# A change to a kernel

A Trainium2 kernel in Tile. Each change is traced through the code before it is run; then its result is given, and at the end why.

## The inputs

From the reference program:

~~~python
D_MODEL = 2048
BATCH = 1
SEQ = 256
DEPTH = 2
GRID_W = 64
CTX_LEN = 256
HEAD_DIM = 128
N_Q_HEADS = 8
N_KV_HEADS = 2
Q_PER_KV = N_Q_HEADS // N_KV_HEADS
ATTN_W = N_Q_HEADS * HEAD_DIM
KV_W = N_KV_HEADS * HEAD_DIM
Q_BLOCK = 128
ATTN_SCALE = HEAD_DIM ** -0.5
ROPE_THETA = 10000.0
AXIS_DIM = HEAD_DIM // 2
N_FREQ = AXIS_DIM // 2
CONV_CH = 1024
CONV_WIDTH = 31
CHUNK = 128
SGU_W = D_MODEL
SGU_GROUPS = 8
SGU_GW = SGU_W // SGU_GROUPS
EV_SPLITS = [KV_W, 2 * KV_W, 2 * KV_W + ATTN_W, 2 * KV_W + 2 * ATTN_W,
             2 * KV_W + 2 * ATTN_W + 2 * CONV_CH]
EV_IN = 2 * KV_W + 2 * ATTN_W + 3 * CONV_CH
EV_MIX = ATTN_W + CONV_CH
OD_IN = 3 * SGU_W
N_EVEN = (DEPTH + 1) // 2
N_ODD = DEPTH // 2
EPS = 1e-6
kernel_name = "hybrid_gqa_conformer_sgu_prefix_block"
_first_inputs = setup_inputs
_narrow_inputs = setup_inputs
~~~

The reference program's inputs, by name, type and shape:

~~~text
x: float32 [1, 256, 2048]
c: float32 [1, 2048]
ctx: float32 [1, 256, 2048]
c_ctx: float32 [2048]
ada_w: float32 [2, 2048, 6144]
ada_b: float32 [2, 6144]
norm_g: float32 [2, 2048]
ev_w_in: float32 [1, 2048, 5632]
ev_q_norm: float32 [1, 128]
ev_k_norm: float32 [1, 128]
ev_dw_w: float32 [1, 31, 1024]
ev_dw_b: float32 [1, 1024]
ev_ln_g: float32 [1, 1024]
ev_ln_b: float32 [1, 1024]
ev_w_out: float32 [1, 2048, 2048]
od_w_in: float32 [1, 2048, 6144]
od_ln_g: float32 [1, 2048]
od_ln_b: float32 [1, 2048]
od_ws: float32 [1, 8, 128, 128]
od_bs: float32 [1, 8, 128]
od_w_out: float32 [1, 2048, 2048]
final_g: float32 [2048]
~~~

## The kernel

This version passes the check below. Parts that the changes do not touch are left out, as marked.

~~~python
# ... lines 1 to 3 stand in the diff
import concourse.tile as tile
from concourse import mybir
from concourse.masks import make_identity
from concourse._compat import with_exitstack
F32 = mybir.dt.float32
F32R = mybir.dt.float32r
AF = mybir.ActivationFunctionType
ALU = mybir.AluOpType
AX = mybir.AxisListType
D = 2048
NKB = 16
T = 256
# ... lines 16 to 21 left out
SMALL = {}
_off = 0
for _n, _w in (
    ("ada_b", 96), ("norm_g", 32), ("dw_w", 8 * CW), ("dw_b", 8), ("ln_g", 8), ("ln_b", 8),
    ("od_ln_g", 16), ("od_ln_b", 16), ("final_g", 16), ("cos", 128), ("sin", 128),
):
# ... lines 28 to 43 stand in the diff
    tc: tile.TileContext,
    xT_d: bass.AP,
    cT_d: bass.AP,
    rows_d: bass.AP,
# ... lines 48 to 54 stand in the diff
    w_uz: bass.AP,
    w_out1: bass.AP,
    wsT_d: bass.AP,
    out_d: bass.AP,
):
# ... lines 60 to 70 stand in the diff
    nc.sync.dma_start(rows, rows_d)
    ccol = con.tile([128, NKB, 32], F32, name="ccol")
    nc.gpsimd.memset(ccol, 0.0)
# ... lines 74 to 79 stand in the diff
        o, tot = SMALL[n]
        return small[:, o + i : o + i + (tot if w is None else w)]
    ident = con.tile([128, 128], F32, name="ident")
    make_identity(nc, ident)
    onesD = con.tile([128, 32], F32, name="onesD")
    nc.vector.memset(onesD, 1.0 / D)
    onesC = con.tile([128, 32], F32, name="onesC")
# ... lines 87 to 89 left out
    epsc = con.tile([128, 1], F32, name="epsc")
    nc.vector.memset(epsc, EPS)
    rowh = con.tile([10, 128], F32R, name="rowh")
    rowl = con.tile([10, 128], F32R, name="rowl")
    nc.vector.tensor_copy(rowh, rows)
# ... lines 95 to 103 stand in the diff
        nc.vector.memset(q4[32 * g : 32 * g + 1, :], 1.0)
    def colsum(p, ones, src, n, tot):
        g = n % 4
        nc.tensor.matmul(p[32 * g : 32 * g + 32, :T], ones, src, start=n < 4, stop=n >= tot - 4, tile_position=(0, 32 * g))
    def colsum_all(p):
        r = tmp.tile([128, T], F32, tag="adar", name="csum", bufs=1)
        nc.scalar.copy(r, p[:, :T])
# ... lines 111 to 116 stand in the diff
    xh = [s8(f"xT{i}") for i in range(2)]
    def load_x():
        for i in range(2):
            nc.sync.dma_start(xh[i], xT_d[:, i * 8 : (i + 1) * 8, :])
    def xb(kb):
        return xh[kb // 8][:, kb % 8, :]
    modv = [con.tile([128, 3, NKB], F32, name=f"modv{i}") for i in range(2)]
    modc = con.tile([128, 2, NKB], F32, name="modc")
    class Job:
# ... lines 126 to 131 stand in the diff
        for u in range(NKB // nk):
            jb = Job()
# ... lines 134 to 141 stand in the diff
                for a in range(nk):
                    kb = u * nk + a
                    for g in range(4):
                        nc.tensor.matmul(st8["p"][32 * g : 32 * g + 32, :w], ccol[:, kb, :],
                                         jb.raw[:, a, g * w : (g + 1) * w], start=kb == 0, stop=kb == NKB - 1,
                                         tile_position=(0, 32 * g))
                if u == NKB // nk - 1:
                    ada_fin(l, c0, cw, st8["p"])
            jb.load, jb.split, jb.mm = load, lambda: None, mm
            js.append(jb)
        return js
    def ada_fin(l, c0, cw, p):
        w = cw // 4
# ... lines 155 to 161 stand in the diff
        for i in range(2 if l == 0 and kind < 2 else 1):
            dst = (modc if i else modv[l])[:, kind, k0 : k0 + 4 * nb].rearrange("p (g b) -> p g b", b=nb)
            src = pt[:, : nb * 128].rearrange("p (b g x) -> p g b x", g=4, x=32)[:, :, :, i]
            ab = sm("ada_b", l * 48 + c0 // 128, 4 * nb).rearrange("p (g b) -> p g b", b=nb)
            nc.vector.tensor_tensor(out=dst, in0=src, in1=ab, op=ALU.add)
# ... lines 167 to 181 stand in the diff
            eng.tensor_tensor(out=jb.lo.rearrange("p a b -> p (a b)"), in0=jb.raw, in1=hv.bitcast(F32),
# ... lines 183 to 209 stand in the diff
        for n, kp in enumerate(kps):
            def mmf(jb, kp=kp, n=n):
                if n == 0:
                    for i in range(len(hs)):
                        accs[i] = bank("acc")
                for i, (h, ch) in enumerate(hs):
                    for kt in range(2):
                        hh, hl = h(kp * 2 + kt)
                        sl = slice(ch * 128, ch * 128 + 128)
                        s0 = n == 0 and kt == 0
                        s1 = n == len(kps) - 1 and kt == 1
                        nc.tensor.matmul(accs[i], hh[:, sl], jb.hi[:, kt, :], start=s0, stop=False)
                        nc.tensor.matmul(accs[i], hh[:, sl], jb.lo[:, kt, :], start=False, stop=False)
                        nc.tensor.matmul(accs[i], hl[:, sl], jb.hi[:, kt, :], start=False, stop=s1)
                if n == len(kps) - 1:
                    for i in range(len(hs)):
                        post(i, accs[i])
            jobs.append(w_job(src_f(kp), 512, mmf))
    def hook(fn):
        jb = Job()
        jb.kind = "H"
        jb.load = jb.split = lambda: None
        jb.mm = fn
        return jb
    def rms_rB(src_half, name):
        pr = bank("rms")
        for i in range(2):
            sq = s8("sq")
            nc.scalar.activation(sq, src_half[i], AF.Square)
            for k in range(8):
                colsum(pr, onesD, sq[:, k, :], i * 8 + k, 16)
        pr = colsum_all(pr)
# ... lines 242 to 267 stand in the diff
        st["rx"] = rms_rB(xh, "rB0")
    def load_ctx():
        st["cx"] = [s8(f"cT{i}") for i in range(2)]
        for i in range(2):
            nc.sync.dma_start(st["cx"][i], cT_d[:, i * 8 : (i + 1) * 8, :])
# ... lines 273 to 291 stand in the diff
            out.append(x)
            want = (i + 1) * len(b) // len(a)
            out.extend(b[n:want])
# ... lines 295 to 338 stand in the diff
            cv[f"p{i // 2}"] = bank("conv")
        p = cv[f"p{i // 2}"]
        for n in range(t0, t1):
            t = TAPS[n]
            w = sm("dw_w", i * CW + t, 1)
# ... lines 344 to 346 left out
            if n == 0:
                nc.vector.tensor_scalar(out=o, in0=y, scalar1=w, scalar2=sm("dw_b", i, 1), op0=ALU.mult, op1=ALU.add)
            else:
                nc.vector.scalar_tensor_tensor(out=o, in0=y, scalar=w, in1=o, op0=ALU.mult, op1=ALU.add)
# ... lines 351 to 389 stand in the diff
            def post_a(a, i=i, da=da):
                part(da, a, g)
            def post_b(a, i=i, da=da, db=db):
                part(db, a, g)
                if last:
                    cv["g"] = gaT
                    nc.scalar.activation(db, db, AF.Sigmoid)
                    nc.vector.tensor_tensor(out=da, in0=da, in1=db, op=ALU.mult)
# ... lines 398 to 407 stand in the diff
    knb = con.tile([128, 128], F32, name="knb")
    pb = bank("knb_p")
    bcast(pb[:, :128], 1)
    nc.scalar.copy(knb, pb[:, :128])
    rtab = {}
    for nm, g in (("q", qnb), ("k", knb)):
        tt = con.tile([128, 2, 4, 64], F32, name=f"rt_{nm}")
        rtab[nm] = tt
        for c in range(2):
            co, si = sm("cos", c * 64, 64), sm("sin", c * 64, 64)
            for n, (gg, cs) in enumerate(((0, co), (1, si), (0, si), (1, co))):
                nc.vector.tensor_tensor(out=tt[:, c, n, :], in0=g[:, gg * 64 : gg * 64 + 64], in1=cs, op=ALU.mult)
    def rope(dst, src, nm, c, nh):
        def tb(n):
            return rtab[nm][:, c, n : n + 1, :].broadcast_to([128, nh, 64])
# ... lines 423 to 435 stand in the diff
            junk = tmp.tile([128, 128], F32, tag="sqj", name="sqj", bufs=1)
            nc.scalar.activation(junk, src[:, h * 128 : (h + 1) * 128], AF.Square, scale=HD ** -0.5,
                                 accum_out=ssq[:, h : h + 1])
        rsqrt(ssq, ssq)
        if mul is not None:
            nc.vector.tensor_scalar(out=ssq, in0=ssq, scalar1=mul, scalar2=None, op0=ALU.mult)
        return ssq
# ... lines 443 to 453 stand in the diff
            rope(kr, s3, "k", i, 2)
        else:
            nc.vector.tensor_tensor(out=kr, in0=s3, in1=knb.unsqueeze(1).broadcast_to([128, 2, 128]), op=ALU.mult)
        pt = bank("ktp")
        for h in range(2):
            nc.tensor.transpose(pt[:, h * 128 : (h + 1) * 128], kr[:, h, :], ident)
        nc.scalar.copy(at["kT"][:, :, i * 128 : (i + 1) * 128], pt[:, :256].rearrange("p (h k) -> p h k", h=2))
    def rope_q(i, cg):
        if "qT" not in at:
            at["qT"] = s8("qT", (NQ, T))
            at["rq"] = {}
        src = q_sb[:, i, cg * 512 : (cg + 1) * 512]
        at["rq"][i, cg] = head_rstd(src, 4, "qss", HD ** -0.5)
        qr = tmp.tile([128, 4, 128], F32, tag="P", name="qr", bufs=3)
        rope(qr, src.rearrange("p (h d) -> p h d", h=4), "q", i, 4)
        pt = bank("qtp")
        for h in range(4):
            nc.tensor.transpose(pt[:, h * 128 : (h + 1) * 128], qr[:, h, :], ident)
        nc.scalar.copy(at["qT"][:, cg * 4 : cg * 4 + 4, i * 128 : (i + 1) * 128],
                       pt.rearrange("p (h k) -> p h k", h=4))
    def attn_head(kvh, c, hq):
        h = kvh * 4 + hq
        S = bank("S")
# ... lines 477 to 482 left out
        nc.scalar.activation(P, S, AF.Exp, bias=mx[:, 1:2], scale=rq, accum_out=mx[:, 2:3])
# ... lines 484 to 486 left out
    def attn_tr(kvh, c, hq):
# ... lines 488 to 491 left out
        for kc in range(4):
            nc.tensor.transpose(pt[:, kc * 128 : (kc + 1) * 128], P[:, kc * 128 : (kc + 1) * 128], ident)
        nc.scalar.copy(at["PT"][:, :, hq, :], pt.rearrange("p (c q) -> p c q", c=4))
    def attn_pv(kvh, c):
        if "mix" not in at:
# ... lines 497 to 507 stand in the diff
        for p in range(2):
            s = slice(p * 4, p * 4 + 4)
            split_act(at["mix"][:, s, :], at["h"][0][:, s, :], at["h"][1][:, s, :])
    def attn_steps():
        out = []
        todo = [(kvh, c, hq) for kvh in range(NKV) for c in range(2) for hq in range(4)]
        for n in range(len(todo) + 2):
            if n < len(todo):
                out.append(lambda n=n: attn_head(*todo[n]))
            if n >= 2:
                out.append(lambda n=n: attn_tr(*todo[n - 2]))
                if n % 4 == 1:
                    out.append(("za", lambda n=n: attn_pv(*todo[n - 2][:2])))
        out.append(("za", attn_fin))
        return out
# ... lines 523 to 525 left out
    def out_part(w, l, h, fin, kbs, last):
        segs = []
        for cg in range(8):
            js = []
            def post(a, cg=cg):
                for b in range(2):
                    kb = 2 * cg + b
                    nc.vector.scalar_tensor_tensor(out=xb(kb), in0=a[:, b * T : (b + 1) * T],
                                                   scalar=modv[l][:, 2, kb : kb + 1], in1=xb(kb), op0=ALU.mult,
# ... lines 535 to 541 stand in the diff
    def rms_acc(key):
        def fin(cg):
            if cg == 0:
                l1[key] = bank("rms1")
# ... lines 546 to 551 stand in the diff
    def rstd_of(key, name):
        rB = tmp.tile([128, T], F32, tag="rB", name=name, bufs=2)
        rsqrt(rB, colsum_all(l1[key])[:, :T])
        return rB
    def prep1():
# ... lines 557 to 562 left out
    def h1(kb):
        a, b = l1["h"][kb // 8]
        return a[:, kb % 8, :], b[:, kb % 8, :]
    def v_part():
        js = []
        for cg in range(4):
            def post(i, a, cg=cg):
                if cg == 0:
                    l1[f"v{i}"] = s8(f"v{i}", (2048,))
                    l1[f"st{i}"] = con.tile([128, 4, 6], F32, name=f"bst{i}")
# ... lines 573 to 585 left out
    def sgu_const():
# ... lines 587 to 591 left out
        for j in range(2):
            pb = bank("bs_p")
# ... lines 594 to 601 left out
    def sgu_mixed(i):
        if i % 4 == 0:
            l1[f"m{i // 4}"] = s8(f"m{i // 4}")
        pm = bank("sgu")
# ... lines 606 to 619 left out
    def u_part():
        js = []
        for i in range(8):
            def post(a, i=i):
                ub = tmp.tile([128, 2, T], F32, tag="sg", name="ub", bufs=3)
                nc.scalar.activation(ub.rearrange("p a b -> p (a b)"), a, AF.Gelu_apprx_tanh)
# ... lines 626 to 632 stand in the diff
        for i in range(8):
            def post(a, i=i):
                if i % 4 == 0:
                    l1[f"mh{i // 4}"] = (s8("m1h", dt=F32R), s8("m1l", dt=F32R))
                zb = tmp.tile([128, 2, T], F32, tag="sg", name="zb", bufs=3)
                nc.scalar.activation(zb.rearrange("p a b -> p (a b)"), a, AF.Silu)
                s = slice((2 * i) % 8, (2 * i) % 8 + 2)
                m = l1[f"m{i // 4}"][:, s, :]
# ... lines 641 to 647 stand in the diff
        return a[:, kb % 8, :], b[:, kb % 8, :]
    def final():
        rB = rstd_of("r2", "rB2")
        for g in range(4):
# ... lines 652 to 660 stand in the diff
        jb.key = key
        return jb
    def drain(key, n=None):
        k = 0
        while side[key] and (n is None or k < n):
            s = side[key].pop(0)
# ... lines 667 to 700 stand in the diff
    deadline, n = {}, 0
    for j in plan:
        if j.kind == "H":
            if hasattr(j, "key"):
# ... lines 705 to 708 left out
    for j in plan:
# ... lines 710 to 716 left out
        while ns < len(work) and ns < p + SA:
            if id(work[ns]) in pos:
                work[ns].split()
            ns += 1
        j.mm()
        if j.kind == "W":
# ... lines 723 to 729 stand in the diff
def _rows4(w):
    k, c = w.shape
    return np.ascontiguousarray(
        w.reshape(k // 512, 4, 128, c // 256, 256).transpose(3, 0, 2, 1, 4).reshape(c // 256, k // 512, 128, 1024))
def _rows2(w):
    k, c = w.shape
    return np.ascontiguousarray(
        w.reshape(k // 256, 2, 128, c // 512, 512).transpose(3, 0, 2, 1, 4).reshape(c // 512, k // 256, 128, 1024))
def _cols(v):
    return np.ascontiguousarray(v.reshape(-1, 128).T)
def _layout(i):
# ... lines 741 to 747 left out
    w_in = a["ev_w_in"][0][:, perm]
# ... lines 749 to 754 left out
    parts = {
# ... lines 756 to 763 left out
    ccol = np.stack([a["c"][0].reshape(NKB, 128).T, a["c_ctx"].reshape(NKB, 128).T], axis=-1)
    def xt(x):
        return np.ascontiguousarray(x.T.reshape(NKB, 128, T).transpose(1, 0, 2))
    od = a["od_w_in"][0]
# ... lines 768 to 775 stand in the diff
        "wsT": np.ascontiguousarray(a["od_ws"][0].transpose(2, 0, 1)),
    }
def kernel(**inputs):
    import concourse.bacc as bacc
    from concourse.bass_utils import run_bass_kernel_spmd
    arrays = _layout(inputs)
    nc = bacc.Bacc("TRN2", target_bir_lowering=False, num_devices=1)
# ... lines 783 to 789 stand in the diff
    return np.ascontiguousarray(np.asarray(o).transpose(1, 0, 2).reshape(D, T).T)[None]
~~~

## The check

Each version is built for the chip and then run in the instruction-level simulator with its race detector on. The run must end, and the outputs must be finite and agree with the reference within bounds. A version can fail by a data race, a semaphore race, a deadlock, NaN or inf, wrong values, a read of memory that it has not written, or a refusal by the build. The simulator fills memory that was never written with NaN and refuses most reads of bytes that still belong to an earlier tile. Tile gives a tile its slot at its first write; tiles of one tag take their slots in the order in which the code first writes them, while other ready work may be reordered; a deadlock over slots is found when the kernel is built.

## Change 1, to the kernel above

~~~diff
--- before.py
+++ after.py
@@ -1,3 +1,4 @@
+import math
 from contextlib import ExitStack
 import numpy as np
 import concourse.bass as bass
@@ -28,16 +29,27 @@
     SMALL[_n] = (_off, _w)
     _off += _w
 SMALL_W = _off
-RW = 8
+RE = lambda nc: nc.vector
+BANKS = {"acc": "a", "S": "s", "conv": "m", "ada": "m"}
+BUFS = {"a": 4, "s": 1, "m": 3}
+ZG = ()
+P2 = 2
+RW = 7
 LA = 8
 SA = 3
 POOL = 4
-P0 = 66
-P1 = 104
+P0 = 60
+P1 = 116
 NG = 4
-G = 4
-XTRA = 8
-GK = NKB // G
+F0 = 0
+F1 = 16
+PACE = 1.3
+GROUPS = ((0, 2), (2, 2), (4, 4), (8, 4), (12, 4))
+G = len(GROUPS)
+XTRA = (0, 0, 0, 0)
+TSET = ((0, 4096), (0, 5120), (1, 5120))
+NCOLS = [(l, c) for l in range(2) for c in range(0, 6144, 256) if (l, c // 1024 * 1024) not in TSET]
+NOFF = {lc: 256 * n for n, lc in enumerate(NCOLS)}
 @with_exitstack
 def backbone_kernel(
     ctx: ExitStack,
@@ -48,7 +60,10 @@
     ccol_d: bass.AP,
     small_d: bass.AP,
     ada_d: bass.AP,
-    w_kvq: bass.AP,
+    adat_d: bass.AP,
+    crow_d: bass.AP,
+    w_kv: bass.AP,
+    w_q: bass.AP,
     w_gate: bass.AP,
     w_out0: bass.AP,
     w_v: bass.AP,
@@ -60,11 +75,12 @@
     nc = tc.nc
     con = ctx.enter_context(tc.tile_pool(name="con", bufs=1))
     ring = ctx.enter_context(tc.tile_pool(name="ring", bufs=3))
-    big = ctx.enter_context(tc.tile_pool(name="big", bufs=13))
+    big = ctx.enter_context(tc.tile_pool(name="big", bufs=14))
     tmp = ctx.enter_context(tc.tile_pool(name="tmp", bufs=2))
     psum = ctx.enter_context(tc.tile_pool(name="psum", bufs=8, space=bass.MemoryType.PSUM))
     def bank(name):
-        return psum.tile([128, 512], F32, tag="b", name=name)
+        tag = BANKS.get(name, "m")
+        return psum.tile([128, 512], F32, tag=tag, name=name, bufs=BUFS[tag])
     def s8(name, shape=(8, T), dt=F32):
         return big.tile([128] + list(shape), dt, tag="s8", name=name)
     rows = con.tile([10, 128], F32, name="rows")
@@ -74,6 +90,9 @@
     cin = con.tile([128, NKB, 2], F32, name="cin")
     nc.sync.dma_start(cin, ccol_d)
     nc.scalar.activation(ccol[:, :, 0:2], cin, AF.Silu)
+    crow = tmp.tile([4, 512], F32, tag="sg", name="crow", bufs=3)
+    nc.sync.dma_start(crow, crow_d)
+    nc.scalar.activation(crow, crow, AF.Silu)
     small = con.tile([128, SMALL_W], F32, name="small")
     nc.sync.dma_start(small, small_d)
     def sm(n, i=0, w=None):
@@ -95,9 +114,18 @@
     nc.vector.tensor_tensor(out=rowl, in0=rows, in1=rowh.bitcast(F32), op=ALU.subtract)
     sel = con.tile([10, 10], F32R, name="sel")
     nc.vector.tensor_copy(sel, ident[0:10, 0:10])
-    def bcast(dst, n):
-        nc.tensor.matmul(dst, sel[:, n : n + 1].broadcast_to([10, 128]), rowh, start=True, stop=False)
-        nc.tensor.matmul(dst, sel[:, n : n + 1].broadcast_to([10, 128]), rowl, start=False, stop=True)
+    def bcast(dst, n, hi=rowh, lo=rowl, k=10):
+        nc.tensor.matmul(dst, sel[0:k, n : n + 1].broadcast_to([k, 128]), hi, start=True, stop=False)
+        nc.tensor.matmul(dst, sel[0:k, n : n + 1].broadcast_to([k, 128]), lo, start=False, stop=True)
+    cb = s8("cb", (2048,))
+    crh = tmp.tile([4, 512], F32R, tag="sg", name="crh", bufs=3)
+    crl = tmp.tile([4, 512], F32R, tag="sg", name="crl", bufs=3)
+    nc.vector.tensor_copy(crh, crow)
+    nc.vector.tensor_tensor(out=crl, in0=crow, in1=crh.bitcast(F32), op=ALU.subtract)
+    for q in range(4):
+        pb = bank("cb_p")
+        bcast(pb, q, crh, crl, 4)
+        nc.scalar.copy(cb[:, q * 512 : (q + 1) * 512], pb)
     q4 = con.tile([128, 128], F32, name="q4")
     nc.vector.memset(q4, 0.0)
     for g in range(4):
@@ -111,6 +139,9 @@
         o = bank("csum_p")
         nc.tensor.matmul(o[:, :T], q4, r, start=True, stop=True)
         return o
+    wrm = con.tile([128, 1], F32, name="wrm")
+    def warm(func):
+        nc.scalar.activation(wrm, epsc, func)
     def rsqrt(dst, src):
         nc.scalar.activation(dst, src, AF.Sqrt, bias=epsc)
         nc.vector.reciprocal(dst, dst)
@@ -126,6 +157,34 @@
         raw = None
         pool = False
     def ada_jobs(l, c0, cw):
+        return adat_jobs(l, c0) if (l, c0) in TSET else adan_jobs(l, c0, cw)
+    def adat_jobs(l, c0):
+        js = []
+        n = TSET.index((l, c0))
+        res = con.tile([128, 8, 2], F32, name=f"adat{n}")
+        for t in range(8):
+            for q in range(2):
+                jb = Job()
+                jb.kind = "A"
+                def load(jb=jb, t=t, q=q):
+                    jb.raw = ring.tile([128, 1024], F32, tag="raw", name="traw", bufs=RW)
+                    nc.sync.dma_start(jb.raw, adat_d[n, t, q])
+                def mm(jb=jb, t=t, q=q):
+                    nc.vector.scalar_tensor_tensor(
+                        out=jb.raw, in0=jb.raw, scalar=1.0, in1=cb[:, q * 1024 : (q + 1) * 1024], op0=ALU.mult,
+                        op1=ALU.mult, accum_out=res[:, t, q : q + 1])
+                    if t == 7 and q == 1:
+                        kind, k0 = c0 // D, (c0 % D) // 128
+                        dst = modv[l][:, kind, k0 : k0 + 8]
+                        nc.vector.tensor_tensor(out=dst, in0=res[:, :, 0], in1=res[:, :, 1], op=ALU.add)
+                        nc.vector.tensor_tensor(out=dst, in0=dst, in1=sm("ada_b", l * 48 + c0 // 128, 8), op=ALU.add)
+                        if kind == 1:
+                            nc.vector.scalar_tensor_tensor(out=dst, in0=dst, scalar=1.0,
+                                                           in1=sm("norm_g", l * NKB + k0, 8), op0=ALU.add, op1=ALU.mult)
+                jb.load, jb.split, jb.mm = load, lambda: None, mm
+                js.append(jb)
+        return js
+    def adan_jobs(l, c0, cw):
         js = []
         nk, w = 1024 // cw, cw // 4
         st8 = {}
@@ -134,8 +193,9 @@
             jb.kind = "A"
             def load(jb=jb, u=u):
                 jb.raw = ring.tile([128, nk, cw], F32, tag="raw", name="araw", bufs=RW)
+                d0 = NOFF[l, c0 // 256 * 256] + c0 % 256
                 nc.sync.dma_start(
-                    jb.raw, ada_d[l, u * nk * 128 : (u + 1) * nk * 128, c0 : c0 + cw].rearrange("(a p) c -> p a c", p=128))
+                    jb.raw, ada_d[u * nk * 128 : (u + 1) * nk * 128, d0 : d0 + cw].rearrange("(a p) c -> p a c", p=128))
             def mm(jb=jb, u=u):
                 if u == 0:
                     st8["p"] = bank("ada")
@@ -155,7 +215,7 @@
         r = tmp.tile([128, 256], F32, tag="adar", name="adar", bufs=1)
         nc.scalar.copy(r[:, :w], p[:, :w])
         pt = bank("adat")
-        nb = w // 128
+        nb = max(1, w // 128)
         for b in range(nb):
             nc.tensor.transpose(pt[:, b * 128 : (b + 1) * 128], r[:, b * 128 : (b + 1) * 128], ident)
         kind, k0 = c0 // D, (c0 % D) // 128
@@ -167,15 +227,15 @@
             if kind == 1:
                 ng = sm("norm_g", l * NKB + k0, 4 * nb).rearrange("p (g b) -> p g b", b=nb)
                 nc.vector.scalar_tensor_tensor(out=dst, in0=dst, scalar=1.0, in1=ng, op0=ALU.add, op1=ALU.mult)
-    def w_job(src, width, mmf):
+    def w_job(src, width, mmf, tot=1024):
         jb = Job()
         jb.kind = "W"
         def load():
-            jb.raw = ring.tile([128, 1024], F32, tag="raw", name="raw", bufs=RW)
+            jb.raw = ring.tile([128, tot], F32, tag="raw", name="raw", bufs=RW)
             nc.sync.dma_start(jb.raw, src)
         def split():
-            jb.hi = ring.tile([128, 1024 // width, width], F32R, tag="whi", name="whi")
-            jb.lo = ring.tile([128, 1024 // width, width], F32R, tag="wlo", name="wlo")
+            jb.hi = ring.tile([128, tot // width, width], F32R, tag="whi", name="whi")
+            jb.lo = ring.tile([128, tot // width, width], F32R, tag="wlo", name="wlo")
             hv = jb.hi.rearrange("p a b -> p (a b)")
             nc.scalar.activation(hv, jb.raw, AF.Copy)
             eng = nc.gpsimd if jb.pool else nc.vector
@@ -183,27 +243,28 @@
                               op=ALU.subtract)
         jb.load, jb.split, jb.mm = load, split, lambda: mmf(jb)
         return jb
-    def w_rows(jobs, src_f, kbs, h, accs, first, last, post):
-        kqs = sorted({kb // 4 for kb in kbs})
-        for n, kq in enumerate(kqs):
-            def mmf(jb, kq=kq, n=n):
+    def w_rows(jobs, src, kbs, h, post):
+        accs = {}
+        parts = [(kq, [kb % 4 for kb in kbs if kb // 4 == kq]) for kq in sorted({kb // 4 for kb in kbs})]
+        for n, (kq, kts) in enumerate(parts):
+            def mmf(jb, kq=kq, n=n, kts=kts):
                 if n == 0:
                     accs["t"] = bank("acc")
                 a = accs["t"]
-                for kt in range(4):
-                    kb = kq * 4 + kt
-                    hh, hl = h(kb)
+                for kt in kts:
+                    hh, hl = h(kq * 4 + kt)
+                    k = kt - kts[0]
                     for b in range(2):
                         o = a[:, b * T : (b + 1) * T]
-                        wh, wl = jb.hi[:, kt, b * 128 : (b + 1) * 128], jb.lo[:, kt, b * 128 : (b + 1) * 128]
-                        end = n == len(kqs) - 1 and kt == 3
-                        nc.tensor.matmul(o, wh, hh, start=(n == 0 and kt == 0 and b == 0), stop=False,
+                        wh, wl = jb.hi[:, k, b * 128 : (b + 1) * 128], jb.lo[:, k, b * 128 : (b + 1) * 128]
+                        end = n == len(parts) - 1 and kt == kts[-1]
+                        nc.tensor.matmul(o, wh, hh, start=(n == 0 and kt == kts[0] and b == 0), stop=False,
                                          skip_group_check=True)
                         nc.tensor.matmul(o, wh, hl, start=False, stop=False, skip_group_check=True)
                         nc.tensor.matmul(o, wl, hh, start=False, stop=end, skip_group_check=True)
-                if n == len(kqs) - 1:
+                if n == len(parts) - 1:
                     post(a)
-            jobs.append(w_job(src_f(kq), 256, mmf))
+            jobs.append(w_job(src[kq][:, kts[0] * 256 : (kts[-1] + 1) * 256], 256, mmf, len(kts) * 256))
     def w_cols(jobs, src_f, kbs, hs, post):
         kps = sorted({kb // 2 for kb in kbs})
         accs = {}
@@ -242,26 +303,27 @@
         rB = tmp.tile([128, T], F32, tag="rB", name=name, bufs=2)
         rsqrt(rB, pr[:, :T])
         return rB
+    def split_act(src, hi, lo):
+        nc.scalar.activation(hi, src, AF.Copy)
+        nc.vector.tensor_tensor(out=lo, in0=src, in1=hi.bitcast(F32), op=ALU.subtract)
     def make_h(src_f, rB, shift, scale, hh, hl, kbs, m=8):
         for k0 in range(kbs[0], kbs[-1] + 1, 2):
             t = tmp.tile([128, 2, T], F32, tag="ht", name="ht", bufs=3)
             nc.vector.tensor_tensor(out=t, in0=src_f(k0), in1=rB.unsqueeze(1).broadcast_to([128, 2, T]), op=ALU.mult)
             for k in range(2):
                 kb = k0 + k
-                nc.scalar.activation(hh[:, kb % m, :], t[:, k, :], AF.Identity, bias=shift[:, kb : kb + 1],
-                                     scale=scale[:, kb : kb + 1])
-                nc.scalar.activation(t[:, k, :], t[:, k, :], AF.Identity, bias=shift[:, kb : kb + 1],
-                                     scale=scale[:, kb : kb + 1])
+                nc.vector.tensor_scalar(out=t[:, k, :], in0=t[:, k, :], scalar1=scale[:, kb : kb + 1],
+                                        scalar2=shift[:, kb : kb + 1], op0=ALU.mult, op1=ALU.add)
             s = slice(k0 % m, k0 % m + 2)
-            nc.vector.tensor_tensor(out=hl[:, s, :], in0=t, in1=hh[:, s, :].bitcast(F32), op=ALU.subtract)
+            split_act(t, hh[:, s, :], hl[:, s, :])
     side = {"attn": [], "conv": []}
     q_sb = s8("q_sb", (2, 1024))
-    kv_sb = s8("kv_sb", (4, 512))
-    zaT = s8("zaT")
-    zbT = s8("zbT")
+    zT = {}
     gaT = s8("gaT")
     gbT = s8("gbT")
     h0 = {}
+    at = {}
+    cv = {}
     hc = {}
     st = {}
     def stats0():
@@ -273,19 +335,24 @@
     def statsc():
         st["rc"] = rms_rB(st["cx"], "rBc")
     def prep_x(g):
-        h0[g] = s8("h0", (2, GK, T), F32R)
-        make_h(lambda k: xh[k // 8][:, k % 8 : k % 8 + 2, :], st["rx"], modv[0][:, 0], modv[0][:, 1], h0[g][:, 0],
-               h0[g][:, 1], range(g * GK, g * GK + GK), GK)
-    def prep_c(g):
-        hc[g] = s8("hc", (2, GK, T), F32R)
-        make_h(lambda k: st["cx"][k // 8][:, k % 8 : k % 8 + 2, :], st["rc"], modc[:, 0], modc[:, 1], hc[g][:, 0],
-               hc[g][:, 1], range(g * GK, g * GK + GK), GK)
+        k0, n = GROUPS[g]
+        if k0 % 4 == 0:
+            st["h"] = s8("h0", (2, 4, T), F32R)
+        h = st["h"]
+        for kb in range(k0, k0 + n):
+            h0[kb] = (h[:, 0, kb % 4, :], h[:, 1, kb % 4, :])
+        make_h(lambda k: xh[k // 8][:, k % 8 : k % 8 + 2, :], st["rx"], modv[0][:, 0], modv[0][:, 1], h[:, 0], h[:, 1],
+               range(k0, k0 + n), 4)
+    def prep_c(kq):
+        h = s8("hc", (2, 4, T), F32R)
+        for kb in range(kq * 4, kq * 4 + 4):
+            hc[kb] = (h[:, 0, kb % 4, :], h[:, 1, kb % 4, :])
+        make_h(lambda k: st["cx"][k // 8][:, k % 8 : k % 8 + 2, :], st["rc"], modc[:, 0], modc[:, 1], h[:, 0], h[:, 1],
+               range(kq * 4, kq * 4 + 4), 4)
     def hx(kb):
-        a = h0[kb // GK]
-        return a[:, 0, kb % GK, :], a[:, 1, kb % GK, :]
+        return h0[kb]
     def hcx(kb):
-        a = hc[kb // GK]
-        return a[:, 0, kb % GK, :], a[:, 1, kb % GK, :]
+        return hc[kb]
     def weave(a, b):
         out, n = [], 0
         for i, x in enumerate(a):
@@ -295,44 +362,72 @@
             n = want
         return out + b[n:]
     def ada_group(g):
-        return weave(ada_jobs(0, g * GK * 128, GK * 128), ada_jobs(0, D + g * GK * 128, GK * 128))
+        k0, n = GROUPS[g]
+        return weave(adan_jobs(0, k0 * 128, n * 128), adan_jobs(0, D + k0 * 128, n * 128))
     def part(dst, a, g):
         if g == 0:
             nc.scalar.copy(dst, a)
         else:
             nc.vector.tensor_tensor(out=dst, in0=a, in1=dst, op=ALU.add)
-    def kvq_part(g, cgs):
+    def kv_part():
+        js = []
+        accs = {}
+        for kq in range(4):
+            js.append(hook(lambda kq=kq: prep_c(kq)))
+            for cg in range(2):
+                def mmf(jb, cg=cg, kq=kq):
+                    for i, h in enumerate((hx, hcx)):
+                        if kq == 0:
+                            accs[i, cg] = bank("acc")
+                        for k in range(4):
+                            hh, hl = h(kq * 4 + k)
+                            for c in range(2):
+                                o = accs[i, cg][:, c * 256 : (c + 1) * 256]
+                                sl = slice(c * 128, c * 128 + 128)
+                                end = kq == 3 and k == 3
+                                nc.tensor.matmul(o, hh[:, sl], jb.hi[:, k, :], start=kq == 0 and k == 0 and c == 0,
+                                                 stop=False, skip_group_check=True)
+                                nc.tensor.matmul(o, hh[:, sl], jb.lo[:, k, :], start=False, stop=False,
+                                                 skip_group_check=True)
+                                nc.tensor.matmul(o, hl[:, sl], jb.hi[:, k, :], start=False, stop=end,
+                                                 skip_group_check=True)
+                        if kq == 3:
+                            if "kv" not in at:
+                                at["kv"] = s8("kv_sb", (4, 512))
+                            nc.scalar.copy(at["kv"][:, 2 * i : 2 * i + 2, cg * 256 : (cg + 1) * 256],
+                                           accs[i, cg].rearrange("p (a b) -> p a b", a=2))
+                            if cg == 0:
+                                for c in (2 * i, 2 * i + 1):
+                                    side["attn"].append(lambda c=c: rope_k(c))
+                js.append(w_job(w_kv[cg, kq], 256, mmf))
+        return js
+    def q_part(g):
         js = []
         last = g == G - 1
-        for cg in cgs:
+        for cg in range(2):
             def post(i, a, cg=cg):
-                if cg == 0:
-                    part(kv_sb[:, i, :], a, g)
-                    if last:
-                        side["attn"].append(lambda: rope_k(i))
-                else:
-                    part(q_sb[:, i, (cg - 1) * 512 : cg * 512], a, g)
-                    if last:
-                        side["attn"].append(lambda: rope_q(i, cg - 1))
-            hs = [(hx, 0), (hx, 1)] + ([(hcx, 0), (hcx, 1)] if cg == 0 else [])
-            w_cols(js, lambda kp, cg=cg: w_kvq[cg, kp], range(g * GK, g * GK + GK), hs, post)
-            if cg == 2 and last:
-                js.append(hook(lambda: side["attn"].extend(attn_steps())))
+                part(q_sb[:, i, cg * 512 : (cg + 1) * 512], a, g)
+                if last:
+                    side["attn"].append(lambda: rope_q(i, cg))
+            w_cols(js, lambda kp, cg=cg: w_q[cg, kp], range(GROUPS[g][0], sum(GROUPS[g])), [(hx, 0), (hx, 1)], post)
         return js
-    def z_part(g, which):
+    def z_part(which, g=None):
         js = []
-        dst = zaT if which == 0 else zbT
+        kbs = range(16) if g is None else range(GROUPS[g][0], sum(GROUPS[g]))
         for i in range(4):
             cg = (0 if which == 0 else 12) + i
-            accs = {}
             def post(a, i=i):
-                d = dst[:, 2 * i : 2 * i + 2, :].rearrange("p a b -> p (a b)")
-                part(d, a, g)
-                if g == G - 1:
-                    nc.scalar.activation(d, d, AF.Silu)
-            w_rows(js, lambda kq, cg=cg: w_gate[cg, kq], range(g * GK, g * GK + GK), hx, accs, True, True, post)
+                if which not in zT:
+                    zT[which] = s8(f"z{which}T")
+                d = zT[which][:, 2 * i : 2 * i + 2, :].rearrange("p a b -> p (a b)")
+                if g is None:
+                    nc.scalar.activation(d, a, AF.Silu)
+                else:
+                    part(d, a, g)
+                    if g == G - 1:
+                        nc.scalar.activation(d, d, AF.Silu)
+            w_rows(js, w_gate[cg], kbs, hx, post)
         return js
-    cv = {}
     TAPS = [PAD] + [t for t in range(CW) if t != PAD]
     def conv_taps(i, t0, t1):
         if i % 2 == 0 and t0 == 0:
@@ -351,39 +446,38 @@
         if i % 2 == 1 and t1 == CW:
             cv["y"] = cv["g"]
             nc.scalar.copy(cv["y"][:, i - 1 : i + 1, :].rearrange("p a b -> p (a b)"), p)
-    def conv_mean():
+    def conv_stats():
         pm = bank("cmean")
-        for i in range(8):
-            colsum(pm, onesC, cv["y"][:, i, :], i, 8)
+        for b in range(8):
+            colsum(pm, onesC, cv["y"][:, b, :], b, 8)
         pm = colsum_all(pm)
-        nc.vector.tensor_tensor(out=cv["y"], in0=cv["y"],
-                                in1=pm[:, :T].unsqueeze(1).broadcast_to([128, 8, T]), op=ALU.subtract)
-    def conv_var():
-        sq = s8("sq")
-        nc.scalar.activation(sq, cv["y"], AF.Square)
         pv = bank("cvar")
-        for i in range(8):
-            colsum(pv, onesC, sq[:, i, :], i, 8)
-        pv = colsum_all(pv)
+        for p in range(4):
+            y = cv["y"][:, 2 * p : 2 * p + 2, :]
+            nc.vector.tensor_tensor(out=y, in0=y, in1=pm[:, :T].unsqueeze(1).broadcast_to([128, 2, T]),
+                                    op=ALU.subtract)
+            sq = tmp.tile([128, 2, T], F32, tag="sg", name="csq", bufs=3)
+            nc.scalar.activation(sq, y, AF.Square)
+            for b in range(2):
+                colsum(pv, onesC, sq[:, b, :], 2 * p + b, 8)
+        warm(AF.Sqrt)
         cv["r"] = tmp.tile([128, T], F32, tag="rB", name="rBv", bufs=2)
-        rsqrt(cv["r"], pv[:, :T])
+        rsqrt(cv["r"], colsum_all(pv)[:, :T])
+        warm(AF.Silu)
         cv["h"] = (s8("mBh", dt=F32R), s8("mBl", dt=F32R))
     def conv_fin(p):
-        s = slice(p * 4, p * 4 + 4)
+        s = slice(p * 2, p * 2 + 2)
         y = cv["y"][:, s, :]
-        nc.vector.tensor_tensor(out=y, in0=y, in1=cv["r"].unsqueeze(1).broadcast_to([128, 4, T]), op=ALU.mult)
-        for i in range(p * 4, p * 4 + 4):
+        nc.vector.tensor_tensor(out=y, in0=y, in1=cv["r"].unsqueeze(1).broadcast_to([128, 2, T]), op=ALU.mult)
+        for i in range(p * 2, p * 2 + 2):
             nc.scalar.activation(cv["y"][:, i, :], cv["y"][:, i, :], AF.Silu, bias=sm("ln_b", i, 1),
                                  scale=sm("ln_g", i, 1))
-        nc.vector.tensor_tensor(out=y, in0=y, in1=zbT[:, s, :], op=ALU.mult)
+        nc.vector.tensor_tensor(out=y, in0=y, in1=zT[1][:, s, :], op=ALU.mult)
         split_act(y, cv["h"][0][:, s, :], cv["h"][1][:, s, :])
-    def split_act(src, hi, lo):
-        nc.scalar.activation(hi, src, AF.Copy)
-        nc.vector.tensor_tensor(out=lo, in0=src, in1=hi.bitcast(F32), op=ALU.subtract)
     def glu_part(g):
         js = []
         last = g == G - 1
-        kbs = range(g * GK, g * GK + GK)
+        kbs = range(GROUPS[g][0], sum(GROUPS[g]))
         for i in range(4):
             da = gaT[:, 2 * i : 2 * i + 2, :].rearrange("p a b -> p (a b)")
             db = gbT[:, 2 * i : 2 * i + 2, :].rearrange("p a b -> p (a b)")
@@ -398,10 +492,10 @@
                     for b in (2 * i, 2 * i + 1):
                         for t0 in range(0, CW, 4):
                             side["conv"].append(lambda b=b, t0=t0: conv_taps(b, t0, min(CW, t0 + 4)))
-            w_rows(js, lambda kq, i=i: w_gate[4 + i, kq], kbs, hx, {}, True, True, post_a)
-            w_rows(js, lambda kq, i=i: w_gate[8 + i, kq], kbs, hx, {}, True, True, post_b)
+            w_rows(js, w_gate[4 + i], kbs, hx, post_a)
+            w_rows(js, w_gate[8 + i], kbs, hx, post_b)
         return js
-    qnb = con.tile([128, 128], F32, name="qnb")
+    qnb = tmp.tile([128, 128], F32, tag="sqj", name="qnb", bufs=1)
     pb = bank("qnb_p")
     bcast(pb[:, :128], 0)
     nc.scalar.copy(qnb, pb[:, :128])
@@ -423,13 +517,12 @@
         e, o = src[:, :, 0:64], src[:, :, 64:128]
         t1 = tmp.tile([128, nh, 64], F32, tag="rp1", name="rp1", bufs=1)
         t2 = tmp.tile([128, nh, 64], F32, tag="rp2", name="rp2", bufs=1)
-        nc.vector.tensor_tensor(out=t1, in0=e, in1=tb(0), op=ALU.mult)
-        nc.vector.tensor_tensor(out=t2, in0=o, in1=tb(1), op=ALU.mult)
-        nc.vector.tensor_tensor(out=dst[:, :, 0:64], in0=t1, in1=t2, op=ALU.subtract)
-        nc.vector.tensor_tensor(out=t1, in0=e, in1=tb(2), op=ALU.mult)
-        nc.vector.tensor_tensor(out=t2, in0=o, in1=tb(3), op=ALU.mult)
-        nc.vector.tensor_tensor(out=dst[:, :, 64:128], in0=t1, in1=t2, op=ALU.add)
-    at = {}
+        RE(nc).tensor_tensor(out=t1, in0=e, in1=tb(0), op=ALU.mult)
+        RE(nc).tensor_tensor(out=t2, in0=o, in1=tb(1), op=ALU.mult)
+        RE(nc).tensor_tensor(out=dst[:, :, 0:64], in0=t1, in1=t2, op=ALU.subtract)
+        RE(nc).tensor_tensor(out=t1, in0=e, in1=tb(2), op=ALU.mult)
+        RE(nc).tensor_tensor(out=t2, in0=o, in1=tb(3), op=ALU.mult)
+        RE(nc).tensor_tensor(out=dst[:, :, 64:128], in0=t1, in1=t2, op=ALU.add)
     def head_rstd(src, n, name, mul=None):
         ssq = tmp.tile([128, n], F32, tag=name, name=name, bufs=4)
         for h in range(n):
@@ -443,11 +536,11 @@
     def rope_k(i):
         if "kT" not in at:
             at["kT"] = con.tile([128, NKV, 512], F32, name="kT")
-        src = kv_sb[:, i, 0:256]
+        src = at["kv"][:, i, 0:256]
         r = head_rstd(src, 2, "kss")
-        kr = tmp.tile([128, 2, 128], F32, tag="kr", name="kr")
+        kr = tmp.tile([128, 2, 128], F32, tag="kr", name="kr", bufs=1)
         for h in range(2):
-            nc.vector.tensor_scalar(out=kv_sb[:, i, h * 128 : (h + 1) * 128], in0=kv_sb[:, i, h * 128 : (h + 1) * 128],
+            nc.vector.tensor_scalar(out=at["kv"][:, i, h * 128 : (h + 1) * 128], in0=at["kv"][:, i, h * 128 : (h + 1) * 128],
                                     scalar1=r[:, h : h + 1], scalar2=None, op0=ALU.mult)
         s3 = src.rearrange("p (h d) -> p h d", h=2)
         if i < 2:
@@ -497,11 +590,11 @@
             at["mix"] = s8("mixA")
         o = bank("O")
         for kc in range(4):
-            nc.tensor.matmul(o, kv_sb[:, kc, 256 + kvh * 128 : 384 + kvh * 128],
+            nc.tensor.matmul(o, at["kv"][:, kc, 256 + kvh * 128 : 384 + kvh * 128],
                              at["PT"][:, kc, :, :].rearrange("p h q -> p (h q)"), start=kc == 0, stop=kc == 3)
         s = slice(kvh * 4, kvh * 4 + 4)
         t = slice(c * 128, c * 128 + 128)
-        nc.vector.tensor_tensor(out=at["mix"][:, s, t], in0=o.rearrange("p (h q) -> p h q", h=4), in1=zaT[:, s, t],
+        nc.vector.tensor_tensor(out=at["mix"][:, s, t], in0=o.rearrange("p (h q) -> p h q", h=4), in1=zT[0][:, s, t],
                                 op=ALU.mult)
     def attn_fin():
         at["h"] = (s8("mAh", dt=F32R), s8("mAl", dt=F32R))
@@ -535,7 +628,7 @@
                                                    op1=ALU.add)
                 if last:
                     fin(cg)
-            w_rows(js, lambda kq, cg=cg: w[cg, kq], kbs, h, {}, True, True, post)
+            w_rows(js, w[cg], kbs, h, post)
             segs += js
         return segs
     l1 = {}
@@ -546,6 +639,11 @@
             sq = tmp.tile([128, 2, T], F32, tag="sg", name="sq2", bufs=3)
             s = slice((2 * cg) % 8, (2 * cg) % 8 + 2)
             nc.scalar.activation(sq, xh[cg // 4][:, s, :], AF.Square)
+            if key == "r2":
+                for kb in (2 * cg, 2 * cg + 1):
+                    nc.scalar.activation(xb(kb), xb(kb), AF.Copy, scale=sm("final_g", kb, 1))
+            if cg == 6:
+                warm(AF.Sqrt)
             for b in range(2):
                 colsum(l1[key], onesD, sq[:, b, :], 2 * cg + b, 16)
         return fin
@@ -626,7 +724,7 @@
                 sgu_mixed(i)
                 m = l1[f"m{i // 4}"][:, (2 * i) % 8 : (2 * i) % 8 + 2, :]
                 nc.vector.tensor_tensor(out=m, in0=m, in1=ub, op=ALU.mult)
-            w_rows(js, lambda kq, i=i: w_uz[i, kq], range(16), h1, {}, True, True, post)
+            w_rows(js, w_uz[i], range(16), h1, post)
         return js
     def z1_part():
         js = []
@@ -641,7 +739,7 @@
                 nc.vector.tensor_tensor(out=m, in0=m, in1=zb, op=ALU.mult)
                 hi, lo = l1[f"mh{i // 4}"]
                 split_act(m, hi[:, s, :], lo[:, s, :])
-            w_rows(js, lambda kq, i=i: w_uz[8 + i, kq], range(16), h1, {}, True, True, post)
+            w_rows(js, w_uz[8 + i], range(16), h1, post)
         return js
     def hm1(kb):
         a, b = l1[f"mh{kb // 8}"]
@@ -652,9 +750,6 @@
             s = slice((g * 4) % 8, (g * 4) % 8 + 4)
             o = xh[g // 2][:, s, :]
             nc.vector.tensor_tensor(out=o, in0=o, in1=rB.unsqueeze(1).broadcast_to([128, 4, T]), op=ALU.mult)
-            for k in range(4):
-                kb = g * 4 + k
-                nc.scalar.activation(xb(kb), xb(kb), AF.Copy, scale=sm("final_g", kb, 1))
             nc.sync.dma_start(out_d[:, g * 4 : g * 4 + 4, :], o)
     def need(key):
         jb = hook(lambda: drain(key))
@@ -667,34 +762,36 @@
             (s[1] if isinstance(s, tuple) else s)()
             k += 1
     g0 = ada_group(0)
-    n = len(g0) // 2
-    plan = g0[:n] + [hook(load_x), hook(stats0)] + g0[n:] + [hook(load_ctx), hook(lambda: prep_x(0))]
+    plan = [hook(load_x)] + g0 + [hook(stats0), hook(lambda: prep_x(0))]
     gate0 = ada_jobs(0, 2 * D, 1024) + ada_jobs(0, 2 * D + 1024, 1024)
     ada1 = [j for c in range(4) for j in ada_jobs(1, c * 1024, 1024)]
     extra = gate0 + ada1
-    for g in range(G - 1):
-        body = kvq_part(g, (1, 2)) + z_part(g, 0) + z_part(g, 1) + glu_part(g)
-        body += ([hook(statsc)] if g == 0 else []) + [hook(lambda g=g: prep_c(g))] + kvq_part(g, (0,))
-        more, extra = extra[:XTRA], extra[XTRA:]
-        plan += weave(body, ada_group(g + 1) + more) + [hook(lambda g=g: prep_x(g + 1))]
+    for g in range(G):
+        body = q_part(g) + glu_part(g)
+        for w in ZG:
+            body += z_part(w, g)
+        if g < G - 1:
+            more, extra = extra[: XTRA[g]], extra[XTRA[g] :]
+            plan += weave(body, ada_group(g + 1) + more) + [hook(lambda g=g: prep_x(g + 1))]
     za_ready = hook(lambda: st.__setitem__("za", True))
-    conv_tail = hook(lambda: side["conv"].extend([conv_mean, conv_var, lambda: conv_fin(0), lambda: conv_fin(1)]))
+    conv_tail = hook(lambda: side["conv"].extend([conv_stats] + [lambda p=p: conv_fin(p) for p in range(4)]))
     o0a = out_part(w_out0, 0, hm, None, range(8), False)
     o0b = out_part(w_out0, 0, hm, rms_acc("r1"), range(8, 16), True)
-    glu = glu_part(G - 1)
-    kvq = [hook(lambda: prep_c(G - 1))] + kvq_part(G - 1, (0, 1, 2))
-    zs = z_part(G - 1, 0) + [za_ready] + z_part(G - 1, 1) + [conv_tail]
-    body = glu[:NG] + kvq + glu[NG:] + zs + [need("attn")] + o0a + [need("conv")] + o0b
-    plan += weave(body, extra)
-    plan += [hook(prep1), hook(sgu_const)]
+    kv = [hook(load_ctx), hook(statsc)] + kv_part() + [hook(lambda: side["attn"].extend(attn_steps()))]
+    zs = ([] if 0 in ZG else z_part(0)) + [za_ready] + ([] if 1 in ZG else z_part(1)) + [conv_tail]
+    body += kv + zs + [need("attn")] + o0a
+    nb = (len(extra) - F0) * len(body) // (len(body) + len(o0b))
+    plan += weave(body, extra[:nb]) + [need("conv")] + extra[nb : nb + F0] + weave(o0b, extra[nb + F0 :])
     late1 = ada_jobs(1, 2 * D, 1024) + ada_jobs(1, 2 * D + 1024, 1024)
     s1 = out_part(w_out1, 1, hm1, rms_acc("r2"), range(16), True)
+    plan += [hook(prep1), hook(sgu_const)] + late1[:F1]
+    late1 = late1[F1:]
     plan += weave(v_part() + u_part() + z1_part(), late1)
     plan += s1 + [hook(final)]
     nw = 0
     for j in plan:
         if j.kind == "W":
-            j.pool = P0 <= nw < P1 and nw % 4 < POOL
+            j.pool = P0 <= nw < P1 and nw % 4 < P2
             nw += 1
     work = [j for j in plan if j.kind != "H"]
     pos = {id(j): n for n, j in enumerate(work)}
@@ -723,7 +820,7 @@
             for key in ("attn", "conv"):
                 ahead = [n for k, n in deadline.items() if k == key and n > p]
                 left = sum(x.kind == "W" for x in work[p + 1 : ahead[0]]) if ahead else 0
-                for _ in range(-(-len(side[key]) // max(1, left))):
+                for _ in range(math.ceil(PACE * len(side[key]) / max(1, left))):
                     if side[key] and isinstance(side[key][0], tuple) and side[key][0][0] == "za" and "za" not in st:
                         break
                     drain(key, 1)
@@ -768,8 +865,11 @@
     return {
         "xT": xt(a["x"][0]), "cT": xt(a["ctx"][0]), "rows": np.ascontiguousarray(rows),
         "ccol": np.ascontiguousarray(ccol), "small": np.ascontiguousarray(small),
-        "ada": a["ada_w"],
-        "w_kvq": _rows2(w_in[:, :1536]), "w_gate": _rows4(w_in[:, 1536:]), "w_out0": _rows4(a["ev_w_out"][0]),
+        "ada": np.concatenate([a["ada_w"][l][:, c : c + 256] for l, c in NCOLS], axis=1),
+        "adat": np.stack([a["ada_w"][l][:, c : c + 1024].T.reshape(8, 128, 2, 1024).transpose(0, 2, 1, 3)
+                          for l, c in TSET]),
+        "crow": a["c"].reshape(4, 512),
+        "w_kv": _rows4(w_in[:, :512]), "w_q": _rows2(w_in[:, 512:1536]), "w_gate": _rows4(w_in[:, 1536:]), "w_out0": _rows4(a["ev_w_out"][0]),
         "w_v": _rows2(od[:, 2048:4096]),
         "w_uz": _rows4(np.concatenate([od[:, :2048], od[:, 4096:]], axis=1)),
         "w_out1": _rows4(a["od_w_out"][0]),
@@ -783,7 +883,7 @@
     args = [nc.dram_tensor(n, v.shape, mybir.dt.from_np(v.dtype), kind="ExternalInput").ap()
             for n, v in arrays.items()]
     args.append(nc.dram_tensor("out_0_dram", (128, NKB, T), F32, kind="ExternalOutput").ap())
-    with tile.TileContext(nc) as tc:
+    with tile.TileContext(nc, schedule_with_timeline_sim=True) as tc:
         backbone_kernel(tc, *args)
     r = run_bass_kernel_spmd(nc, [arrays], core_ids=[0])
     o = r.results[0]["out_0_dram"]
~~~

### Trace

1. Diff in order.
 - Constants: RW 8→7, five uneven GROUPS, TSET/NCOLS/NOFF, bank tags a/s/m (4+1+3 PSUM banks).
 - Arguments: adat, crow, w_kv and w_q are added.
 - Pools: `big` goes 13→14 and `bank` gets tags.
 - crow/crh/crl in `sg`, `cb` in `s8`, `bcast` with k rows.
 - `warm`, writing `wrm`.
 - `adat_jobs` on VectorE with `accum_out`; `adan_jobs` with remapped columns.
 - `ada_fin`: `nb = max(1, w // 128)`.
 - `w_job` width `tot`; `w_rows` over partial kq.
 - `make_h` on VectorE; h0/hc per kb.
 - kv split into `kv_part`, q into `q_part`, z into lazy `zT` tiles.
 - Conv statistics merged; qnb moved to tag `sqj`; `kr` bufs 1.
 - `final_g` scaling moved into `rms_acc`.
 - Plan reordered, PACE, host layouts, scheduler flag.

2. Banks. The tags sum to 4+1+3 = 8, which is all of PSUM. `ada_group` weaves two `adan_jobs`, so two "ada" banks are open together, both tag m. `ada_fin` needs one more, "adat": three. The first "ada" bank is read by `nc.scalar.copy(r[:, :w], p[:, :w])` before "adat" is written, so it can release. `kv_part` opens accs[i, cg] for i, cg in 0..1: four tag-a banks, and no other "acc" job lies between its jobs in the plan. In the tail, m holds one conv, one ada and one transient. `rms1` opens in o0b, after `need("conv")`. Closed.

3. s8 slots, 14. After the groups: cb 1, xT 2, h0 4, q_sb, gaT, gbT = 10. With cT 2 the count is 12; gbT falls free after the last GLU product. An hc tile dies after its two jobs. At kq 3, kv_sb fits. Later the peak is cb, xT 2, h0 4, gaT, kv, qT, z0, z1, mix, PT = 14. Layer 1: cb, xT 2, h 4, m 1, mh 4 = 12 once v is dead. No slot cycle shows in the printed lines.

4. SBUF. `big` adds 8192 bytes, `raw` drops 4096, `kr` drops 1024 and qnb drops 512. Several con/tmp tiles are in omitted lines, so the total cannot be formed.

5. Column remap. NCOLS skips 1024-wide blocks in TSET; otherwise columns stay consecutive in order. For (0, 512) with cw 512, NOFF is 512 and the next 512 columns are contiguous. (1, 4096) is not in TSET and goes to `adan_jobs`. `d0` addresses the right columns.

6. `ada_group(0)`: `k0, n = GROUPS[0]` = (0, 2), so the calls are `adan_jobs(0, 0, 256)` and `adan_jobs(0, 2048, 256)`. Then `nk, w = 1024 // cw, cw // 4` = 4, 64. Four jobs run, u = 0..3, with kb = 4u + a. At kb 0, four matmuls write `p[32g:32g+32, :64]` from `jb.raw[:, a, 64g:64g+64]`; start is at kb 0 and stop at kb 15. Each g is its own quadrant, so `first_mm` stays separate, as the Trainium skill's PSUM page says for quadrants. The bank ends with 64 valid columns.

7. `ada_fin(0, 0, 256, p)`: w = 64. `r` is [128, 256] in tag `adar`, bufs 1. `nc.scalar.copy(r[:, :w], p[:, :w])` writes columns 0..63 only. Then `nb = max(1, w // 128)` = 1. The question is whether the transpose is limited to 64 columns. It is `nc.tensor.transpose(pt[:, b * 128 : (b + 1) * 128], r[:, b * 128 : (b + 1) * 128], ident)` with b = 0, so it reads `r[:, 0:128]`. Columns 64..127 have no writer under this tile.

8. Could an earlier occupant have filled those bytes? The other user of `adar` is the `csum` tile in `colsum_all`, which writes all 256 columns. Its first call is from `stats0`, and the plan is `[hook(load_x)] + g0 + [hook(stats0), ...]`, so it comes after g0. The first `ada_fin` is therefore the first holder of that slot, and the bytes were never written: NaN in the simulator. Even if an older tile had been there, the bytes would belong to that tile.

9. Follow the value. The transpose turns column m of `r` into row m of `pt`, so partitions 64..127 come from the unwritten columns. `src = pt[:, : nb * 128].rearrange("p (b g x) -> p g b x", g=4, x=32)[:, :, :, i]` takes all 128 partitions, and `dst` is `modv[0][:, 0, 0:4]`. Columns 0 and 1 are not rewritten by group 1, whose k0 is 2. `prep_x(0)` then reads shift and scale for kb 0 and 1 with half the partitions bad.

10. Is the layout right apart from that? With w = 64 a quadrant g holds half a 128-row block, yet `dst` takes one column per g: four columns for two blocks. The values would be wrong even on partitions 0..63. The groups with n = 4 have w = 128, nb = 1, and agree. So the fault is confined to GROUPS[0] and GROUPS[1], and it is certain on every schedule.

11. `adat_jobs`. `cb` is written by four ScalarE copies from bcast banks before any job. K = 4: `sel[0:4, n:n+1]` against crh [4, 512] is legal. The product is SBUF fp32, in place at equal offsets, with `accum_out` to res. gate0 is the first 32 of 96 extra jobs; nb = 96·78//94 = 79, spread over 78 body entries, so the 32nd falls near entry 31, before o0a at 62. modv[0][:, 2] is ready.

12. Partial `w_rows`: for group 0, kts = [0, 1], source columns 0..511, tot 512, hi [128, 2, 256], k = 0, 1. Group 1: kts = [2, 3], columns 512..1023. Consistent. h0 kb 0..3 share one tile written in two halves, and each half is read after its own prep.

13. `rms_acc("r2")`: Square reads xh before the in-place `final_g` copy, and Tile tracks the order. qnb is read by the rtab build before `junk` takes the `sqj` slot. `conv_stats` writes `csq` before colsum reads it. These close.

14. Weighing. Steps 6 to 10 give a certain fault in the first ada group: a PE transpose over 64 columns of `r` that nobody wrote. It precedes every later value. Nothing printed shows an earlier build refusal, though the SBUF total is not closed. The forecast is that the run stops at this read of unwritten memory; if the read itself is let through, NaN in modv follows.

Verdict before the run: it reads memory that it has not written, or goes out of bounds (chance of passing: 4 in 100).

### Result

The version produced NaN or inf.

~~~text
NonfiniteError: adat_318 has 256 nan elements, 50%
~~~

## Trying a fix

Steps 7 to 10 found this. The read of `adat_318` takes 128 partitions by 4 quadrant columns, 512 elements; the 256 NaN are partitions 64..127, from unwritten `r[:, 64:128]`. A repair must supply whole 128-column blocks and one `dst` column per block.

~~~diff
--- before.py
+++ after.py
@@ -187,5 +187,5 @@
     def adan_jobs(l, c0, cw):
         js = []
-        nk, w = 1024 // cw, cw // 4
+        nk, w = 1024 // cw, max(128, cw // 4)
         st8 = {}
         for u in range(NKB // nk):
@@ -204,5 +204,5 @@
                     for g in range(4):
                         nc.tensor.matmul(st8["p"][32 * g : 32 * g + 32, :w], ccol[:, kb, :],
-                                         jb.raw[:, a, g * w : (g + 1) * w], start=kb == 0, stop=kb == NKB - 1,
+                                         jb.raw[:, a, g * w % cw : g * w % cw + w], start=kb == 0, stop=kb == NKB - 1,
                                          tile_position=(0, 32 * g))
                 if u == NKB // nk - 1:
@@ -212,5 +212,6 @@
         return js
     def ada_fin(l, c0, cw, p):
-        w = cw // 4
+        w = max(128, cw // 4)
+        nq = cw // w
         r = tmp.tile([128, 256], F32, tag="adar", name="adar", bufs=1)
         nc.scalar.copy(r[:, :w], p[:, :w])
@@ -221,10 +222,10 @@
         kind, k0 = c0 // D, (c0 % D) // 128
         for i in range(2 if l == 0 and kind < 2 else 1):
-            dst = (modc if i else modv[l])[:, kind, k0 : k0 + 4 * nb].rearrange("p (g b) -> p g b", b=nb)
-            src = pt[:, : nb * 128].rearrange("p (b g x) -> p g b x", g=4, x=32)[:, :, :, i]
-            ab = sm("ada_b", l * 48 + c0 // 128, 4 * nb).rearrange("p (g b) -> p g b", b=nb)
+            dst = (modc if i else modv[l])[:, kind, k0 : k0 + nq * nb].rearrange("p (g b) -> p g b", b=nb)
+            src = pt[:, : nb * 128].rearrange("p (b g x) -> p g b x", g=4, x=32)[:, :nq, :, i]
+            ab = sm("ada_b", l * 48 + c0 // 128, nq * nb).rearrange("p (g b) -> p g b", b=nb)
             nc.vector.tensor_tensor(out=dst, in0=src, in1=ab, op=ALU.add)
             if kind == 1:
-                ng = sm("norm_g", l * NKB + k0, 4 * nb).rearrange("p (g b) -> p g b", b=nb)
+                ng = sm("norm_g", l * NKB + k0, nq * nb).rearrange("p (g b) -> p g b", b=nb)
                 nc.vector.scalar_tensor_tensor(out=dst, in0=dst, scalar=1.0, in1=ng, op0=ALU.add, op1=ALU.mult)
     def w_job(src, width, mmf, tot=1024):
~~~

For cw 256, w becomes 128: quadrants 0 and 1 hold the two blocks, quadrants 2 and 3 repeat them, so copy and transpose read only written data. `nq` = 2 limits dst, bias and norm_g to k0 and k0+1. For cw 512 and 1024 nothing changes. No tile grows. The risk is a later fault hidden so far, in the new kv, adat or reordered tail; the printed lines show none. Chance of passing: 84 in 100.

The patched version passed the check.

The run confirms that the patched version passes the check; it was not run on a chip. The patch cures the fault and keeps the uneven `GROUPS`. It gives up the 64-column matmuls: for cw 256 quadrants 2 and 3 repeat quadrants 0 and 1; the repeats are copied and transposed, but `src` leaves them out. Looping over `nq` quadrants, with the copy and transpose cut to their rows, is another way to mend `mm` and `ada_fin`, which was not tried. No hunk was tested alone.

## Why change 1 failed

The rule that decides the case is the stated check's: memory that was never written is NaN. Before the change cw was 512 or 1024, so w was at least 128 and the copy covered all that the transpose read.

A chip would be harmed, by the code: stale SBUF would enter `modv`, and the 64-column layout misplaces values in any case.

The trace in hindsight. The cause was right, but the predicted symptom was not what the run showed. Steps 6 to 9 decided it.

Step 14 is false in "the run stops at this read of unwritten memory": the transpose ran, and the message counts NaN in its result. Its fallback was NaN in `modv`; the message reports NaN one step earlier, in the `adat` tile that `modv` is computed from.

Step 10 overstates "The values would be wrong even on partitions 0..63": column 0's lower half is correctly placed; column 1 holds block 0's columns 64 to 127 and is wrong. The patched version lacks that layout fault.

The first run already settles step 4's open SBUF total and step 3's question of a slot cycle: the build finished. Step 4 was left open for want of omitted lines. The code that steps 11 to 13 discuss ran to completion in the patched version and passed; their single counts were not tested apart.

To carry over. When a change lets the written width of a tile fall below a block size, as here under a block count clamped with `max(1, ...)`, compare the columns written with the columns the next instruction reads, and recheck which quadrant holds which block.
